# A change to a kernel

A Trainium2 kernel in Tile. Each change is traced through the code before it is run; then its result is given, and at the end why.

## The inputs

From the reference program:

~~~python
D_MODEL = 2048
BATCH = 1
SEQ = 512
DEPTH = 1
RNN_WIDTH = D_MODEL
RNN_BLOCKS = 16
CONV_WIDTH = 4
RG_C = 8.0
N_HEADS = 16
HEAD_DIM = D_MODEL // N_HEADS
KV_RANK = 512
IDX_HEADS = 16
IDX_DIM = 64
TOPK_MAX = 256
Q_BLOCK = 128
PEER_HEADS = 8
PEER_KEYS = 128
PEER_EXPERTS = PEER_KEYS * PEER_KEYS
PEER_QDIM = 256
PEER_TOPK = 16
PEER_CHUNK = 128
EPS = 1e-6
SPLITS = (RNN_WIDTH, N_HEADS * HEAD_DIM, KV_RANK, IDX_HEADS * IDX_DIM, IDX_DIM, IDX_HEADS, D_MODEL, D_MODEL)
IN_WIDTH = sum(SPLITS)
kernel_name = "hybrid_rglru_dsa_peer"
_drawn_inputs = setup_inputs
def setup_inputs(seed: int = 0) -> dict:
    key = jax.random.key(seed)
    ks = jax.random.split(key, 24)
    f32 = jnp.float32
    nrm = lambda k, shape, scale: jax.random.normal(k, shape, f32) * scale
    gain = lambda k, shape: 1.0 + 0.05 * jax.random.normal(k, shape, f32)
    bw = RNN_WIDTH // RNN_BLOCKS
    a_c = jax.random.uniform(ks[9], (DEPTH, RNN_WIDTH), f32, 0.9, 0.999)
    a = a_c ** (1.0 / RG_C)
    rg_lambda = jnp.log(a) - jnp.log1p(-a)
    return {
        "x": nrm(ks[0], (BATCH, SEQ, D_MODEL), 1.0),
        "norm_mix_g": gain(ks[1], (DEPTH, D_MODEL)),
        "w_in": nrm(ks[2], (DEPTH, D_MODEL, IN_WIDTH), D_MODEL ** -0.5),
        "conv_w": nrm(ks[3], (DEPTH, CONV_WIDTH, RNN_WIDTH), CONV_WIDTH ** -0.5),
        "conv_b": nrm(ks[4], (DEPTH, RNN_WIDTH), 0.02),
        "rg_wa": nrm(ks[5], (DEPTH, RNN_BLOCKS, bw, bw), bw ** -0.5),
        "rg_ba": nrm(ks[6], (DEPTH, RNN_WIDTH), 0.1),
        "rg_wx": nrm(ks[7], (DEPTH, RNN_BLOCKS, bw, bw), bw ** -0.5),
        "rg_bx": nrm(ks[8], (DEPTH, RNN_WIDTH), 0.1),
        "rg_lambda": rg_lambda,
        "kv_norm_g": gain(ks[10], (DEPTH, KV_RANK)),
        "w_uk": nrm(ks[11], (DEPTH, N_HEADS, KV_RANK, HEAD_DIM), KV_RANK ** -0.5),
        "w_uv": nrm(ks[12], (DEPTH, N_HEADS, KV_RANK, HEAD_DIM), KV_RANK ** -0.5),
        "idx_ln_g": gain(ks[13], (DEPTH, IDX_DIM)),
        "idx_ln_b": nrm(ks[14], (DEPTH, IDX_DIM), 0.02),
        "w_o": nrm(ks[15], (DEPTH, D_MODEL, D_MODEL), D_MODEL ** -0.5),
        "norm_ffn_g": gain(ks[16], (DEPTH, D_MODEL)),
        "peer_wq": nrm(ks[17], (DEPTH, D_MODEL, PEER_HEADS * PEER_QDIM), D_MODEL ** -0.5),
        "peer_keys1": nrm(ks[18], (DEPTH, PEER_KEYS, PEER_QDIM // 2), (PEER_QDIM // 2) ** -0.5),
        "peer_keys2": nrm(ks[19], (DEPTH, PEER_KEYS, PEER_QDIM // 2), (PEER_QDIM // 2) ** -0.5),
        "peer_u": nrm(ks[20], (DEPTH, PEER_EXPERTS, D_MODEL), D_MODEL ** -0.5),
        "peer_v": nrm(ks[21], (DEPTH, PEER_EXPERTS, D_MODEL), PEER_HEADS ** -0.5),
        "norm_final_g": gain(ks[22], (D_MODEL,)),
    }
def setup_inputs(seed=0):
    import zlib
    import numpy as np
    out = dict(_drawn_inputs(seed))
    spreads = {}
    factors = {'rg_ba': 3.35, 'kv_norm_g': 3.354, 'idx_ln_g': 2.763, 'idx_ln_b': 4.143, 'rg_bx': 4.19}
    for name, (base, spread) in spreads.items():
        noise = np.random.default_rng([zlib.crc32(name.encode()), seed]).standard_normal(out[name].shape)
        drawn = base * np.exp(spread * noise) if base else spread * noise
        out[name] = __import__('jax').numpy.asarray(drawn.astype(out[name].dtype))
    for name, factor in factors.items():
        out[name] = (out[name] * factor).astype(out[name].dtype)
    return out
~~~

## The kernel

This version passes the check below. Parts that the changes do not touch are left out, as marked.

~~~python
from collections import deque
from contextlib import ExitStack
import concourse.bass as bass
import concourse.tile as tile
from concourse import mybir
from concourse.masks import make_identity
F32 = mybir.dt.float32
F32R = mybir.dt.float32r
U32 = mybir.dt.uint32
BF16 = mybir.dt.bfloat16
AF = mybir.ActivationFunctionType
OP = mybir.AluOpType
AX = mybir.AxisListType
S = 512
# ... lines 15 to 23 stand in the diff
E_CONST = 2.718281828459045
BLOCKS = ((0, 0, 1, 16), (16, 1, 3, 8), (40, 4, 4, 4), (56, 8, 8, 1))
def bcast_row(ap, n):
    return bass.AP(tensor=ap.tensor, offset=ap.offset, ap=[[0, 128], [1, n]])
class Pieces:
    def __init__(self, nc, raws, parts, plan, split, load_ahead, split_ahead):
        self.nc, self.raws, self.parts, self.plan, self.split = nc, raws, parts, plan, split
        self.la, self.sa = load_ahead, split_ahead
        self.raw, self.out = {}, {}
        self.loaded = self.done = self.cur = 0
        self.after = {}
        self.extra = None
    def load_to(self, n):
# ... lines 37 to 43 stand in the diff
            for f in self.after.pop(self.loaded, ()):
                f()
            self.loaded += 1
    def split_to(self, n):
        while self.done < min(n, len(self.plan)):
            self.load_to(self.done + 1)
            r, w = self.raw.pop(self.done)
            hi = self.parts.tile([128, 1024], F32R, name="whi")
            lo = self.parts.tile([128, 1024], F32R, name="wlo")
            self.split(hi[:, :w], lo[:, :w], r[:, :w], self.plan[self.done][2])
            self.out[self.done] = (hi, lo)
            self.done += 1
    def next(self, key, ahead=None):
        assert self.plan[self.cur][0] == key, (self.plan[self.cur][0], key)
        i = self.cur
        self.cur += 1
        self.load_to(i + 1)
        self.split_to(i + 1 + (self.sa if ahead is None else ahead))
        self.load_to(i + 1 + self.la)
        return self.out.pop(i)
def program(tc, a, out):
# ... lines 65 to 67 left out
    def pool(stack, name, bufs=1, **kw):
        return stack.enter_context(tc.tile_pool(name=name, bufs=bufs, reuse_waits="tile", **kw))
# ... lines 70 to 72 left out
    big2 = pool(wide, "big2", side="right")
    raws = pool(root, "raws", 3)
# ... lines 75 to 84 left out
        (lo_eng or nc.vector).tensor_tensor(out=lo, in0=src, in1=hi.bitcast(F32), op=OP.subtract)
    plan = []
    V, G = nc.vector, nc.gpsimd
    for kp in range(KT):
        plan.append((("nat", kp), a["wnat"][:, kp], V))
    def plan_col(name, c, eng=V):
        for hf in range(2):
            plan.append(((name, c, hf), a[name][c, hf], eng))
    for c in range(40):
        plan_col("wt", c)
    for hd in range(16):
        plan_col("wt", 40 + 2 * hd)
        if hd % 2 == 0:
            for j in range(2):
                plan.append((("wukv", hd // 2, j), a["wukv"][hd // 2, j], V))
        plan_col("wt", 41 + 2 * hd)
    for n in range(4):
        for kp in range(8):
# ... lines 103 to 112 stand in the diff
        i0 = max(i for k, i in order if k == "u") + 1
        order += [("u", i) for i in range(i0, min(i0 + n, 128))]
    for kind, i in order:
        if kind == "u":
            for hf in range(2):
                plan.append((("u", i, hf), a["ut"][i, hf], G if i < GT0 else V))
        else:
            for pc in range(KT):
                plan.append((("v", i, pc), a["vt"][i, pc], V))
    W = Pieces(nc, raws, parts, plan, split, 5, 2)
    bg = deque()
    def step(n):
        if callable(n):
            n()
            return
        for _ in range(min(n, len(bg))):
            bg.popleft()()
    def flush():
# ... lines 131 to 135 left out
    def col_tile(name, c, xh, xl, p=None, fill=1, t0=0, mid=None):
        p = acc() if p is None else p
        for hf in range(2):
            whi, wlo = W.next((name, c, hf))
            for j in range(8):
                k = hf * 8 + j
                cs = slice(j * 128, (j + 1) * 128)
# ... lines 143 to 147 left out
    ident = consts.tile([128, 128], F32, name="ident")
    half = consts.tile([128, 1], F32, name="half")
    def rstd(v_out, ss, n, scale):
        nc.vector.tensor_scalar(v_out, ss, scale, EPS, op0=OP.mult, op1=OP.add)
        nc.gpsimd.tensor_tensor(out=v_out, in0=v_out, in1=half.to_broadcast([128, n]), op=OP.pow)
    def to_T(nat, th, tl, t, psum=tmp):
        for q in range(KT // 4):
            p = psum()
            for j in range(4):
                k = q * 4 + j
                nc.tensor.transpose(p[:, j * 128:(j + 1) * 128], nat[:, k * 128:(k + 1) * 128], ident)
            sl = (slice(None), slice(q * 4, q * 4 + 4), slice(t * 128, (t + 1) * 128))
            split(th[sl], tl[sl], p.rearrange("p (k t) -> p k t", k=4))
    xg = big.tile([128, KT, S], F32, name="xg", tag="M")
    xn = big2.tile([128, NT, D], F32, name="xn", tag="Tl")
    fst = ExitStack()
    fp = pool(fst, "fp")
    st = ExitStack()
    ixp = pool(st, "ixp")
    nat = pool(st, "nat")
    st0 = ExitStack()
    np_ = pool(st0, "norm", 3)
    H = {}
    rs = nat.tile([128, NT], F32, name="rs")
    gT = nat.tile([128, KT], F32, name="gmT")
    dr0 = pool(st, "dr0", space=bass.MemoryType.DRAM)
# ... lines 174 to 180 left out
    W.after = {0: [load_xt(1, 2)], 1: [load_xt(2, 4)], 2: [load_xt(4, 6), load_xn(0)], 3: [load_xn(1)],
               4: [load_xt(6, 8)], 5: [load_xn(2)], 6: [load_xt(8, 10)], 7: [load_xn(3)], 8: [load_xt(10, 12)],
               10: [load_xt(12, 14)], 11: [load_xt(14, 16)]}
    W.load_to(1)
    make_identity(nc, ident)
    nc.vector.memset(half, -0.5)
# ... lines 187 to 191 left out
    X = {}
# ... lines 193 to 195 left out
    def x_piece(k):
# ... lines 197 to 199 left out
        X[k] = xh, xl
    def x_stat(t):
        nc.scalar.activation(xn[:, t], xn[:, t], AF.Square, accum_out=rs[:, t:t + 1])
    def x_rstd():
        rsB = X["rs"] = nat.tile([128, S], F32, name="rsB", tag="zr")
        rstd(rs, rs, NT, 1.0 / D)
        nc.sync.dma_start(rsd.rearrange("(t p) -> p t", p=128), rs)
        nc.sync.dma_start(rsB, bass.AP(tensor=rsd.tensor, offset=rsd.offset, ap=[[0, 128], [1, S]]))
    def h_scale(k):
        if 0 <= k < KT:
            nc.vector.tensor_tensor(out=xg[:, k], in0=xg[:, k], in1=X["rs"], op=OP.mult)
# ... lines 211 to 226 left out
    W.split_to(1)
    x_gain(1)
    x_piece(1)
    W.split_to(2)
# ... lines 231 to 237 left out
    def load_consts():
        nc.sync.dma_start(kvg, bcast_row(a["kvg"], 512))
        nc.sync.dma_start(ig, bcast_row(a["idxg"], 64))
        nc.sync.dma_start(ib, bcast_row(a["idxb"], 64))
        nc.sync.dma_start(chan, a["chan"])
    W.after[13] = [load_consts]
    CW, CB, BA, BX, LAM = 0, 4, 5, 6, 7
# ... lines 245 to 248 left out
    def softplus0():
# ... lines 250 to 253 left out
        nc.gpsimd.tensor_tensor(out=lt[:, 1], in0=ebase.to_broadcast([128, 16]), in1=lt[:, 0], op=OP.pow)
    def softplus1():
        nc.vector.tensor_scalar(lt[:, 2], lt[:, 1], 2.0, None, op0=OP.add)
# ... lines 257 to 260 left out
        for k in range(8, -1, -1):
            nc.gpsimd.tensor_mul(lt[:, 4], lt[:, 4], lt[:, 3])
            nc.gpsimd.tensor_scalar(lt[:, 4], lt[:, 4], 1.0 / (2 * k + 1), None, op0=OP.add)
        nc.gpsimd.tensor_mul(lt[:, 4], lt[:, 4], lt[:, 2])
    def softplus2():
        nc.vector.tensor_scalar(lt[:, 5], chan[:, LAM], -1.0, 0.0, op0=OP.mult, op1=OP.max)
        nc.vector.scalar_tensor_tensor(sp[:, 0], lt[:, 4], 2.0, lt[:, 5], op0=OP.mult, op1=OP.add)
# ... lines 268 to 275 left out
    def nat_mm(kp, t, w):
        sl = slice(t * 128, (t + 1) * 128)
        for j in range(2):
            c = slice(j * 296, (j + 1) * 296)
            mm3(pk[t][j][:, :296], X[kp][0][:, sl], X[kp][1][:, sl], w[0][:, c], w[1][:, c], kp == 0, kp == KT - 1)
    HP0 = 9
    for kp in range(KT - 1):
        w = W.next(("nat", kp))
# ... lines 284 to 300 left out
    w14, w15 = w, W.next(("nat", KT - 1))
    for t in range(NT):
        nat_mm(KT - 2, t, w14)
        nat_mm(KT - 1, t, w15)
        nc.scalar.activation(nts[:, t, :296], pk[t][0][:, :296], AF.Copy, scale=rs[:, t:t + 1])
# ... lines 306 to 315 left out
    def kv_sq():
        nc.vector.tensor_scalar(wi, nts[:, :, 576:592], 2.0 ** -5, None, op0=OP.mult)
        nc.vector.tensor_reduce(out=ns[:, 1], in_=KI, axis=AX.X, op=OP.add)
        sq = nat.tile([128, 512], F32, name="sq")
        for t in range(NT):
            nc.scalar.activation(sq, CN[:, t], AF.Square, accum_out=ns[:, 0, t:t + 1])
        nc.vector.tensor_scalar(ns[:, 1], ns[:, 1], -1.0 / 64, None, op0=OP.mult)
        nc.vector.tensor_tensor(out=KI, in0=KI, in1=ns[:, 1, :, None].to_broadcast(B64), op=OP.add)
        nc.vector.tensor_tensor(out=k2[:, :, 1], in0=KI, in1=KI, op=OP.mult)
        nc.vector.tensor_reduce(out=ns[:, 2], in_=k2[:, :, 1], axis=AX.X, op=OP.add)
        rstd(ns[:, 2], ns[:, 2], NT, 1.0 / 64)
        rstd(ns[:, 0], ns[:, 0], NT, 1.0 / 512)
    def kv_ln():
        nc.vector.tensor_tensor(out=KI, in0=KI, in1=ns[:, 2, :, None].to_broadcast(B64), op=OP.mult)
        nc.vector.tensor_tensor(out=KI, in0=KI, in1=ig[:, None, :].to_broadcast(B64), op=OP.mult)
        for j in range(2):
            nc.vector.tensor_tensor(out=k2[:, :, j], in0=KI, in1=ib[:, None, :].to_broadcast(B64), op=OP.add)
# ... lines 333 to 335 left out
    def kv_T(t):
        sl = slice(t * 128, (t + 1) * 128)
        p = tmp()
        for j in range(4):
            nc.tensor.transpose(p[:, j * 128:(j + 1) * 128], CN[:, t, j * 128:(j + 1) * 128], ident)
        split(cTh[:, :, sl], cTl[:, :, sl], p.rearrange("p (k t) -> p k t", k=4))
        p2 = tmp()
        nc.tensor.transpose(p2[:, :128], k2[:, t].rearrange("p a d -> p (a d)"), ident)
        nc.scalar.copy(kH[:, sl], p2[:, :128])
        for e, r in enumerate((slice(0, 64), slice(64, 128))):
            nc.vector.tensor_tensor(out=kL[e][r, sl], in0=p2[r, :128], in1=kH[r, sl].bitcast(F32), op=OP.subtract)
    def scores(c, q):
        for i in range(1, NT):
            sl = slice((i - 1) * 128, i * 128)
            n = (i + 1) * 128
            for e in range(2):
# ... lines 352 to 355 left out
                r = ixp.tile([128, S], F32, name="r", bufs=2)
# ... lines 357 to 359 left out
                else:
                    nc.vector.scalar_tensor_tensor(mask[i], r[:, :n], wi[:, i, hd:hd + 1], mask[i],
                                                   op0=OP.mult, op1=OP.add)
    bg.extend([lambda: None, kv_sq, lambda: (kv_ln(), kv_rms()), lambda: (kv_T(0), kv_T(1)),
               lambda: (kv_T(2), kv_T(3))])
    wait = deque()
    for c in range(8):
        p = col_tile("wt", c, hTh, hTl, fill=1, t0=128)
        q = [ixp.tile([128, S - 128], F32R, name=f"qi{e}", bufs=3) for e in range(2)]
        ql = ixp.tile([128, S - 128], F32R, name="qil", bufs=2)
        h0, h1 = slice(0, 64), slice(64, 128)
# ... lines 371 to 376 left out
        if len(wait) > 1 or c > 2:
            scores(*wait.popleft())
        wait.append((c, q))
# ... lines 380 to 396 left out
    sel = deque([select] + [top8] * 16 + [selected])
    RP = {}
    def rt(name, w=S, dt=F32, bufs=1):
        return RP["p"].tile([128, w], dt, name=name, bufs=bufs)
    def rnn_in(n, pxr):
# ... lines 402 to 407 left out
        xc = rt("xc", bufs=2)
        nc.scalar.activation(xc, xb[:, 1:1 + S], AF.Identity, bias=chan[:, CB, n:n + 1],
                             scale=chan[:, CW, n:n + 1])
        for i in range(1, 4):
            nc.vector.scalar_tensor_tensor(xc, xb[:, 1 + i:1 + i + S], chan[:, CW + i, n:n + 1], xc,
                                           op0=OP.mult, op1=OP.add)
# ... lines 414 to 418 left out
    def rnn_gates(n, xc, xch, xcl, gwh, gwl, pgr):
# ... lines 420 to 424 left out
        def s1():
            nc.scalar.activation(thr, pr, AF.Tanh, bias=hb[:, 0, n:n + 1], scale=0.5)
            nc.scalar.activation(thi, pi, AF.Tanh, bias=hb[:, 1, n:n + 1], scale=0.5)
            nc.scalar.activation(thg, pgr, AF.Tanh, scale=0.5)
        def s2():
            nc.scalar.activation(e, thr, AF.Exp, bias=sp[:, 2, n:n + 1], scale=sp[:, 2, n:n + 1])
            nc.scalar.activation(T, thr, AF.Tanh, bias=sp[:, 1, n:n + 1], scale=sp[:, 1, n:n + 1])
            nc.vector.scalar_tensor_tensor(u, thi, 1.0, xc, op0=OP.add, op1=OP.mult)
            nc.vector.tensor_scalar(e, e, 0.5, 0.5, op0=OP.mult, op1=OP.add)
        def s3():
            nc.vector.scalar_tensor_tensor(av, T, 1.0, e, op0=OP.add, op1=OP.mult)
            nc.vector.scalar_tensor_tensor(av, av, 2.0, e, op0=OP.subtract, op1=OP.mult)
            nc.scalar.activation(T, T, AF.Sqrt)
        def s4():
            nc.vector.scalar_tensor_tensor(T, T, -1.0, av, op0=OP.mult, op1=OP.mult)
            nc.vector.tensor_scalar(av, av, -2.0, -1.0, op0=OP.mult, op1=OP.add)
            nc.vector.tensor_mul(u, u, T)
            nc.vector.tensor_tensor_scan(out=h, data0=av, data1=u, initial=0.0, op0=OP.mult, op1=OP.add)
            nc.vector.scalar_tensor_tensor(mixed[:, n], thg, 1.0, h, op0=OP.add, op1=OP.mult)
        bg.extend([s1, s2, s3, s4])
    pend = None
    for n in range(16):
        pxr = col_tile("wt", 8 + 2 * n, hTh, hTl, fill=1)
        if n == 0:
            while wait:
                scores(*wait.popleft())
            st.close()
# ... lines 452 to 459 left out
        for _ in range(2):
            if sel:
                bg.append(sel.popleft())
# ... lines 463 to 465 left out
    def qk_softmax(hd, qh, ql, kh, kl):
# ... lines 467 to 469 left out
        for i in range(NT):
            n = (i + 1) * 128
            m = max(n, 256)
            sl = slice(i * 128, (i + 1) * 128)
            pl = acc() if e and i < 2 else tmp()
            mm3(pl[:, :m], qh[:, sl], ql[:, sl], kh[:, e, :m], kl[:, e, :m], True, True)
            P = ap_.tile([128, n], F32, name=f"P{i}")
            sm = ap_.tile([128, 3], F32, name="sm", bufs=4)
            nc.vector.tensor_tensor_reduce(out=P, in0=pl[:, :n], in1=mask[i], scale=-(128 ** -0.5),
                                           scalar=3e38, op0=OP.add, op1=OP.min, accum_out=sm[:, 0:1])
            nc.scalar.activation(P, P, AF.Exp, bias=sm[:, 0:1], scale=-1.0, accum_out=sm[:, 1:2])
            Ps.append(P)
            SM.append(sm)
# ... lines 483 to 487 left out
    def p_T(Ps):
        PTh, PTl = AP_["PT"]
        for i in range(NT):
            n = (i + 1) * 128
            pt = tmp()
            for k in range(i + 1):
                nc.tensor.transpose(pt[:, k * 128:(k + 1) * 128], Ps[i][:, k * 128:(k + 1) * 128], ident)
# ... lines 495 to 497 left out
            split(dst(PTh), dst(PTl), pt[:, :n].rearrange("p (k q) -> p k q", q=128))
    def o_T(hd, vh, vl, thg):
# ... lines 500 to 502 left out
        for k in range(4):
            q0 = min(k * 128, 256)
            cs = slice(k * 384 + q0, k * 384 + S)
            vs = slice(e * 128, (e + 1) * 128)
            mm3(po[:, q0:], vh[:, k, vs], vl[:, k, vs], PTh[:, cs], PTl[:, cs], k == 0, k == 3)
        nc.vector.scalar_tensor_tensor(thg, thg, 1.0, po, op0=OP.add, op1=OP.mult)
        nc.gpsimd.tensor_tensor(out=mixed[:, hd], in0=mixed[:, hd], in1=thg, op=OP.add)
    last = None
    for hd in range(16):
        p = col_tile("wt", 40 + 2 * hd, hTh, hTl, fill=3)
        if hd == 0:
            while sel:
                bg.append(sel.popleft())
            flush()
            st2.close()
            st = ExitStack()
            ap_ = AP_["p"] = pool(st, "ap")
# ... lines 520 to 529 left out
        if hd % 2 == 0:
            ukh, ukl = W.next(("wukv", hd // 2, 0))
            kh = ap_.tile([128, 2, S], F32R, name="kh")
            kl = ap_.tile([128, 2, S], F32R, name="kl")
            for e in range(2):
                p = acc()
                for c in range(4):
                    cs = slice(c * 256 + e * 128, c * 256 + e * 128 + 128)
# ... lines 538 to 542 left out
            uvh, uvl = W.next(("wukv", hd // 2, 1))
            vh = ap_.tile([128, 4, 256], F32R, name="vh")
            vl = ap_.tile([128, 4, 256], F32R, name="vl")
            for t2 in range(2):
                p = acc()
                for t in range(2):
                    sl = slice((t2 * 2 + t) * 128, (t2 * 2 + t + 1) * 128)
                    for c in range(4):
                        cs = slice(c * 256, c * 256 + 256)
# ... lines 552 to 557 left out
        pg = col_tile("wt", 41 + 2 * hd, hTh, hTl, fill=3)
        thg = ap_.tile([128, S], F32, name="athg", bufs=2)
        nc.scalar.activation(thg, pg, AF.Tanh, scale=0.5)
        last = ((hd, vh, vl), Ps, thg)
    p_T(last[1])
    mTh = big2.tile([128, KT, S], F32R, name="mTh", tag="Th")
    mTl = big2.tile([128, KT, S], F32R, name="mTl", tag="Tl")
    for k in range(2):
        split(mTh[:, k], mTl[:, k], mixed[:, k])
    o_T(*last[0], last[2])
    for k in range(2, KT):
        split(mTh[:, k], mTl[:, k], mixed[:, k])
    st.close()
    fst.close()
    pe = ExitStack()
    dp = pool(pe, "dp")
    h2g = dp.tile([128, D], F32, name="h2g")
    ss = dp.tile([128, NT, 4], F32, name="ss2")
# ... lines 576 to 586 stand in the diff
    gf = xp.tile([128, D], F32, name="gf", bufs=1)
    nc.gpsimd.dma_start(gf, bcast_row(a["gffn"], D))
    rs4 = dp.tile([128, NT], F32, name="rs4")
    def h2_rstd(t):
        rs = rs4[:, t:t + 1]
        nc.gpsimd.tensor_scalar(rs, ss[:, t, 3:], 1.0 / D, rs, op0=OP.mult, op1=OP.add)
        nc.gpsimd.tensor_tensor(out=rs, in0=rs, in1=half, op=OP.pow)
    for t in range(NT):
        H[t] = h2g if t == 0 else xp.tile([128, D], F32, name="h2n", bufs=3)
    def h2_nat(t):
        a1, a2, a3 = slice(0, 1024), slice(1024, 1536), slice(1536, 2048)
        nc.scalar.activation(H[t][:, a1], H[t][:, a1], AF.Copy, scale=rs4[:, t:t + 1])
        nc.vector.tensor_scalar(H[t][:, a2], H[t][:, a2], rs4[:, t:t + 1], None, op0=OP.mult)
# ... lines 600 to 607 stand in the diff
        XS = []
        for t in range(NT):
            xs = xp.tile([128, 512], F32, name="xs")
            nc.sync.dma_start(xs, a["x"][t * 128:(t + 1) * 128, ns])
            XS.append(xs)
        def wo_mm(t, kp, whi, wlo):
            sl = slice(t * 128, (t + 1) * 128)
            for j in range(2):
                k = kp * 2 + j
                c = slice(j * 512, (j + 1) * 512)
                mm3(pa[t], mTh[:, k, sl], mTl[:, k, sl], whi[:, c], wlo[:, c], k == 0, k == KT - 1)
        def x1_out(t):
            X1[t] = x1A[:, ns] if t == 0 else xp.tile([128, 512], F32, name="x1t")
            nc.vector.scalar_tensor_tensor(X1[t], pa[t], 0.5, XS[t], op0=OP.mult, op1=OP.add)
            nc.scalar.activation(XS[t], X1[t], AF.Square, accum_out=ss[:, t, n:n + 1])
            if t:
                nc.gpsimd.dma_start(x1d[(t - 1) * 128:t * 128, ns], X1[t])
        late_ = 2 if n == 3 else 0
        for kp in range(8 - late_):
            w = W.next(("wo", n, kp))
            for t in range(NT):
                wo_mm(t, kp, *w)
        if late_:
            h2h, h2l = mTh, mTl
            ws = [W.next(("wo", n, 8 - late_ + j), 2 - j) for j in range(late_)]
            for t in range(NT):
# ... lines 634 to 637 left out
                if t >= 2:
                    to_T(H.pop(t - 2), h2h, h2l, t - 2, acc)
                h2_nat(t)
        else:
            for t in range(NT):
                x1_out(t)
            for t in range(NT):
                nc.vector.tensor_tensor(out=H[t][:, ns], in0=X1[t], in1=gf[:, ns], op=OP.mult)
        if n == 2:
            nc.vector.tensor_reduce(out=rs4, in_=ss[:, :, :3], axis=AX.X, op=OP.add)
            nc.vector.tensor_scalar(rs4, rs4, 1.0 / D, EPS, op0=OP.mult, op1=OP.add)
    p0 = acc()
    w0 = [W.next(("wq", 0, hf), 1 - hf) for hf in range(2)]
    def wq0(t0):
        for k in range(KT):
            cs = slice(k % 8 * 128, k % 8 * 128 + 128)
            mm3(p0[:, t0:t0 + 256], w0[k // 8][0][:, cs], w0[k // 8][1][:, cs], h2h[:, k, t0:t0 + 256],
                h2l[:, k, t0:t0 + 256], k == 0, k == KT - 1)
    to_T(H.pop(2), h2h, h2l, 2)
    wq0(0)
    to_T(H.pop(3), h2h, h2l, 3)
    W.split_to(W.cur + 1)
    wq0(256)
    xsp.close()
    NLO = 8192 // ND - KT
    hc = pool(pe, "hc")
    h2m = big.tile([128, 8192], F32R, name="h2m", tag="M")
    h2r = hc.tile([128, KT - NLO, ND], F32R, name="h2r")
    h2v = h2m[:, :(KT + NLO) * ND].rearrange("p (k t) -> p k t", t=ND)
    def dense(k):
# ... lines 668 to 675 stand in the diff
    rowno = kx.tile([128, 16, 16], BF16, name="rowno")
    nc.gpsimd.iota(rowno, pattern=[[1, 16], [0, 16]], base=0, channel_multiplier=0,
                   allow_small_or_imprecise_dtypes=True)
    iota = kx.tile([128, 128], F32, name="iota")
    nc.gpsimd.iota(iota, pattern=[[1, 128]], base=0, channel_multiplier=0, allow_small_or_imprecise_dtypes=True)
    idx = kx.tile([128, 2, NT, 8, 16], F32, name="idx")
    ga = kx.tile([128, NT, 8, 16], F32, name="ga")
    tk = pool(tks, "tk")
    bgb = deque()
    def wq_fill():
        for _ in range(4):
            if bg:
                bg.popleft()()
            if bgb:
                bgb.popleft()()
    B4 = [128, NT, 16, 16]
    def key_scores(c, qT):
        pss = tmp()
        for t in range(NT):
            nc.tensor.matmul(pss[:, t * 128:(t + 1) * 128], qT[:, t * 128:(t + 1) * 128], kT[:, c % 2],
                             start=True, stop=True)
        sc = tk.tile([128, NT, 128], F32, name="sc", bufs=2)
        nc.scalar.copy(sc, pss.rearrange("p (t k) -> p t k", t=NT))
        hd, hf = divmod(c, 2)
        if hf == 0:
            key_scores.v = tk.tile([128, 2, NT, 16], F32, name="v12", bufs=2)
            key_scores.i = tk.tile([128, 2, NT, 16], U32, name="i12", bufs=2)
        v12, i12 = key_scores.v, key_scores.i
        for r in range(2):
            s8 = slice(r * 8, r * 8 + 8)
# ... lines 706 to 716 left out
        if hf == 1:
            bg.append(lambda: merge(hd, v12, i12))
    def merge(hd, v12, i12):
        i12f = tk.tile([128, 2, NT, 16], BF16, name="i12f", bufs=2)
        cand = tk.tile([128, NT, 64], F32, name="cand", bufs=2)
        tv = tk.tile([128, NT, 16], F32, name="tv", bufs=2)
        tp = tk.tile([128, NT, 16], U32, name="tp", bufs=2)
        def c1():
            for o, a0, na, nb in BLOCKS:
                B = [128, NT, na, nb]
                nc.vector.tensor_tensor(out=cand[:, :, o:o + na * nb].rearrange("p t (a b) -> p t a b", a=na),
                                        in0=v12[:, 0, :, a0:a0 + na, None].to_broadcast(B),
                                        in1=v12[:, 1, :, None, :nb].to_broadcast(B), op=OP.add)
            nc.scalar.copy(i12f, i12)
        bgb.append(c1)
        cd = [cand[:, t] for t in range(NT)]
        for r in range(2):
            s8 = slice(r * 8, r * 8 + 8)
# ... lines 735 to 745 left out
        xi = tk.tile([128, 2, NT, 16], U32, name="xi")
        xf = tk.tile([128, 4, NT, 16], F32, name="xf")
        abf = tk.tile([128, 2, NT, 16], BF16, name="abf", bufs=2)
        gs = tk.tile([128, NT], F32, name="gs")
        gh = ga[:, :, hd]
        def d1():
# ... lines 752 to 758 left out
            nc.vector.scalar_tensor_tensor(xf[:, 0], xi[:, 0], -11.0, xi[:, 1], op0=OP.add, op1=OP.add)
            nc.vector.tensor_tensor(out=xf[:, 0], in0=xf[:, 0], in1=xf[:, 1], op=OP.add)
            nc.vector.tensor_scalar(xf[:, 1], xf[:, 0], 8.0, 8.0, op0=OP.mult, op1=OP.add)
            nc.vector.tensor_scalar(xf[:, 2], xf[:, 0], 4.0, 24.0, op0=OP.mult, op1=OP.add)
# ... lines 763 to 771 left out
                                    in1=rowno[:, None].to_broadcast(B4), op=OP.is_equal)
            (nc.vector if hd == 7 else nc.gpsimd).tensor_tensor(
                out=eqs[hf], in0=eqs[hf], in1=i12f[:, hf, :, :, None].to_broadcast(B4), op=OP.mult)
        def d3():
            nc.vector.tensor_reduce(out=gs, in_=gh, axis=AX.X, op=OP.add)
            nc.vector.reciprocal(gs, gs)
            nc.vector.tensor_tensor(out=gh, in0=gh, in1=gs[:, :, None].to_broadcast([128, NT, 16]), op=OP.mult)
        def d4(hf):
            nc.vector.tensor_reduce(out=idx[:, hf, :, hd], in_=eqs[hf].rearrange("p t e s -> p t s e"),
                                    axis=AX.X, op=OP.add)
        bgb.extend([d1, lambda: d2(0), lambda: d2(1), d3, lambda: d4(0), lambda: d4(1)])
    prev = None
    for c in range(16):
        p = col_tile("wq", c, h2h, h2l, fill=wq_fill) if c else p0
        if prev:
            key_scores(*prev)
        qT = tk.tile([128, S], F32, name="pqT", bufs=2)
        nc.scalar.copy(qT, p)
# ... lines 790 to 796 stand in the diff
    def u_tile(i, fill, mid=None):
        p = pw.tile([128, 512], F32, name="pw")
        for hf in range(2):
            whi, wlo = W.next(("u", i, hf))
            for j in range(8):
                k = hf * 8 + j
                cs = slice(j * 128, (j + 1) * 128)
                mm3(p[:, :ND], whi[:, cs], wlo[:, cs], *dense(k), k == 0, k == KT - 1)
                if mid and j % 2:
                    mid()
            step(fill)
        z = ep["z"].tile([128, ND], F32, name="z")
        nc.scalar.activation(z, p[:, :ND], AF.Gelu)
        if i < NZ:
            nc.scalar.dma_start(zd[i], z)
        else:
            ZR[i] = z
    def load_g(g):
        gi = GI[g] = ep["zp"].tile([128, NCH, 8, CH], F32, name="gi")
        nc.sync.dma_start(gi, gd[:, :, g * 8:g * 8 + 8].rearrange("c p i t -> p c i t"))
    def load_z(i):
        if i < NZ:
            z = ZR[i] = ep["z"].tile([128, ND], F32, name="z")
            nc.sync.dma_start(z, zd[i])
    def make_a(i):
        z = ZR.pop(i)
        zv = z.rearrange("p (c t) -> p c t", c=NCH)
        nc.vector.tensor_tensor(out=zv, in0=zv, in1=GI[i // 8][:, :, i % 8], op=OP.mult)
        ah = ep["zp"].tile([128, ND], F32R, name="ah", bufs=9)
        al = ep["zp"].tile([128, ND], F32R, name="al", bufs=9)
        split(ah, al, z)
        AR[i] = (ah, al)
    RES = {}
    def v_piece(g, pc):
        whi, wlo = W.next(("v", g, pc))
        res = pc % 4 == 3
        if res and g == 0:
            RES[pc] = pr.tile([128, 512], F32, name=f"pr{pc // 4}")
        p = RES[pc] if res else pw.tile([128, 512], F32, name="pw")
        for i in range(8):
            cs = slice(i * 128, i * 128 + 128)
            ah, al = AR[g * 8 + i]
            mm3(p[:, :ND], whi[:, cs], wlo[:, cs], ah, al, i == 0 and (not res or g == 0),
                i == 7 and (not res or g == NG - 1))
        yo = yT[:, pc // 4 * 3 + pc % 4] if not res else None
        if res and g == NG - 1:
            yo = RES[pc] = ep["z"].tile([128, ND], F32, name="z")
            nc.scalar.copy(yo, p[:, :ND])
        elif not res and g == 0:
            nc.scalar.copy(yo, p[:, :ND])
        elif not res:
            nc.vector.tensor_tensor(out=yo, in0=yo, in1=p[:, :ND], op=OP.add)
    early = ExitStack()
    def gT_prep(t):
        srcs = [idx[:, 0, t], idx[:, 1, t], ga[:, t]]
        pt = pgp.tile([128, 512], F32, name="pg")
        for j, s in enumerate(srcs):
            nc.tensor.transpose(pt[:, j * 128:(j + 1) * 128], s.rearrange("p h s -> p (h s)"), ident)
        o = ep["p"].tile([128, 3, 128], F32, name="gT", bufs=2)
        nc.scalar.copy(o, pt[:, :384].rearrange("p (a t) -> p a t", a=3))
        return o
    def g_batch(tok):
        c, b = divmod(tok - T0, CH)
        if b == 0:
            ep["stg"] = ep["p"].tile([128, 128, CH], F32, name="stg", bufs=2)
        stg = ep["stg"]
        if "gT" not in ep or tok % 128 == 0:
            ep["gT"] = gT_prep(tok // 128)
        iT = ep["gT"]
        j0 = tok % 128
        e1 = ep["p"].tile([128, 4, 128], F32, name="e1", bufs=3)
        e2 = ep["p"].tile([128, 4, 128], F32, name="e2", bufs=3)
# ... lines 869 to 875 left out
        P = []
        def mm():
# ... lines 878 to 880 left out
            P.append(p.rearrange("p (t i) -> p i t", t=4))
        def copy():
            nc.scalar.copy(stg[:, :, b:b + 4], P[0])
            if b + 4 == CH:
# ... lines 885 to 889 left out
    pw = pool(vps, "pw", 4, space=bass.MemoryType.PSUM)
    pgs = ExitStack()
    pgp = pool(pgs, "pgp", 3, space=bass.MemoryType.PSUM)
    GRATE = 0.5
    late = ExitStack()
    lp = pool(late, "late", side="right")
    zs = ExitStack()
    ep = {"z": pool(zs, "zearly", 2, side="right")}
    u_tile(0, wq_fill)
    u_tile(1, wq_fill)
    flush()
    while bgb:
        bgb.popleft()()
    exf = tk.tile([128, 128], F32, name="exf")
    ex1 = tk.tile([128, 128], U32, name="ex1")
    def expert(dst, t):
        nc.vector.scalar_tensor_tensor(exf, idx[:, 0, t].rearrange("p h s -> p (h s)"), 128.0,
                                       idx[:, 1, t].rearrange("p h s -> p (h s)"), op0=OP.mult, op1=OP.add)
        nc.vector.tensor_copy(dst, exf)
# ... lines 909 to 933 stand in the diff
            kind, w, s = seq[st_["issued"]]
            r = lp.tile([128, D], F32, name="rows", bufs=3)
            nc.gpsimd.indirect_dma_start(out=r, out_offset=None, in_=a[kind],
                                         in_offset=bass.IndirectOffsetOnAxis(ap=SETS[w][0][:, s:s + 1], axis=0))
            rows[st_["issued"]] = r
            st_["issued"] += 1
# ... lines 940 to 946 stand in the diff
            nc.vector.scalar_tensor_tensor(r, r, 1.0, hg, op0=OP.mult, op1=OP.mult, accum_out=zg[:, s:s + 1])
            if s % GS == GS - 1:
                sl = slice(s + 1 - GS, s + 1)
                nc.scalar.activation(zg[:, sl], zg[:, sl], AF.Gelu)
                nc.gpsimd.tensor_tensor(out=zg[:, sl], in0=zg[:, sl], in1=gs[:, sl], op=OP.mult)
        else:
            nc.vector.scalar_tensor_tensor(y, r, zg[:, s:s + 1], y, op0=OP.mult, op1=OP.add)
        st_["used"] += 1
    def gather(rate):
        st_["credit"] += rate
        while st_["credit"] >= 1 and st_["used"] < len(seq):
            st_["credit"] -= 1
            use()
    RG = 0.3
    def gather_g():
# ... lines 962 to 968 stand in the diff
    def g_mid():
        slot[0] += GRATE
        if slot[0] < 1:
            return
        slot[0] -= 1
        for steps in list(todo):
            steps.pop()()
        if todo and not todo[0]:
            todo.popleft()
        if toks:
            todo.append(g_batch(toks.popleft()))
    i = GT0
    while toks or todo:
        u_tile(i, gather_g, g_mid)
        i += 1
    pgs.close()
    pr = pool(vps, "pr", space=bass.MemoryType.PSUM)
    early.close()
    kxs.close()
    zs.close()
    ev = ExitStack()
# ... lines 990 to 1016 stand in the diff
            group = n + 1
            if n == NG - 1:
                break
            for pc in range(KT):
                if pc == 2:
                    load_g(n + 1)
                if pc == 9:
                    for j in range(8):
                        load_z(n * 8 + 8 + j)
                v_piece(n, pc)
# ... lines 1027 to 1088 stand in the diff
    ev.close()
    late.close()
    vps.close()
    pe.close()
    root.close()
def layout(inp):
    import numpy as np
    f = {k: np.asarray(v) for k, v in inp.items()}
    c = np.ascontiguousarray
    def tiles(w):
        n = w.shape[1] // 128
        return w.reshape(2, 8, 128, n, 128).transpose(3, 0, 2, 1, 4).reshape(n, 2, 128, 1024)
    w = f["w_in"][0]
    o = np.cumsum([0, 2048, 2048, 512, 1024, 64, 16, 2048, 2048])
    xr, q, ckv, qi, ki, wi, gr, ga = [w[:, o[i]:o[i + 1]] for i in range(8)]
    inter = lambda p, r: np.stack([tiles(p), tiles(r)], 1).reshape(32, 2, 128, 1024)
    d = {}
    d["x"] = c(f["x"][0])
    d["xt"] = c(f["x"][0].T.reshape(16, 128, 512).transpose(1, 0, 2))
    d["g_mix"] = c(f["norm_mix_g"][0].reshape(16, 128).T)
    d["wt"] = c(np.concatenate([tiles(qi), inter(xr, gr), inter(q, ga)], 0))
# ... lines 1110 to 1121 left out
    d["keysT"] = c(np.stack([f["peer_keys1"][0].T, f["peer_keys2"][0].T], 1))
# ... lines 1123 to 1126 left out
    d["gfin"] = c(f["norm_final_g"])
    return d
def kernel(**inputs):
# ... lines 1130 to 1135 left out
    for name, arr in data.items():
        arrays[f"in_{name}"] = arr
        aps[name] = nc.dram_tensor(f"in_{name}", arr.shape, mybir.dt.from_np(arr.dtype), kind="ExternalInput").ap()
    out = nc.dram_tensor("out_y", (S, D), F32, kind="ExternalOutput").ap()
# ... lines 1140 to 1142 left out
    return r.results[0]["out_y"].reshape(1, S, D)
~~~

## The check

Each version is built for the chip and then run in the instruction-level simulator with its race detector on. The run must end, and the outputs must be finite and agree with the reference within bounds. A version can fail by a data race, a semaphore race, a deadlock, NaN or inf, wrong values, a read of memory that it has not written, or a refusal by the build. The simulator fills memory that was never written with NaN and refuses most reads of bytes that still belong to an earlier tile. Tile gives a tile its slot at its first write; tiles of one tag take their slots in the order in which the code first writes them, while other ready work may be reordered; a deadlock over slots is found when the kernel is built.

## Change 1, to the kernel above

~~~diff
--- before.py
+++ after.py
@@ -15,9 +15,11 @@
 D = 2048
 KT = D // 128
 NT = S // 128
-R = 32
-T0 = 128 + R
+SETR = (32,)
+T0 = 128 + sum(SETR)
 ND = S - T0
+CH = 32
+NRAW2 = 1
 EPS = 1e-6
 NEG = -1e30
 SENT = -3e38
@@ -37,7 +39,7 @@
         while self.loaded < min(n, len(self.plan)):
             key, src, eng = self.plan[self.loaded]
             w = src.shape[-1]
-            pool_ = self.extra if self.extra and self.loaded % 4 == 3 else self.raws
+            pool_ = self.extra if self.extra and self.loaded % (3 + NRAW2) > 2 else self.raws
             r = pool_.tile([128, 1024], F32, name="raw")
             self.nc.sync.dma_start(r[:, :w], src)
             self.raw[self.loaded] = (r, w)
@@ -103,10 +105,11 @@
             plan.append((("wo", n, kp), a["wo"][n, kp], V))
     for c in range(16):
         plan_col("wq", c, G if c else V)
-    GT0 = 3
+    GT0 = 5
+    U0 = 34
     NG = 16
-    NZ = 38
-    order = [("u", i) for i in range(32)]
+    NZ = U0 + 6
+    order = [("u", i) for i in range(U0)]
     for g in range(NG):
         order.append(("v", g))
         n = 2 if g < 3 else 3 if g == 3 else 8
@@ -576,11 +579,14 @@
     ex = dp.tile([128, 128], U32, name="ex")
     ga0 = dp.tile([128, 128], F32, name="ga0")
     h2gB = dp.tile([128, D], F32, name="h2gB")
-    exB = dp.tile([128, R], U32, name="exB")
-    gaB = dp.tile([128, R], F32, name="gaB")
+    exB = [dp.tile([128, R], U32, name=f"ex{w}") for w, R in enumerate(SETR)]
+    gaB = [dp.tile([128, R], F32, name=f"ga{w}") for w, R in enumerate(SETR)]
+    kT = dp.tile([128, 2, 128], F32, name="kT")
+    nc.gpsimd.dma_start(kT, a["keysT"])
     x1A = dp.tile([128, D], F32, name="x1A")
     dram = pool(pe, "dram", space=bass.MemoryType.DRAM)
     x1d = dram.tile([S - 128, D], F32, name="x1d")
+    h2d = dram.tile([T0 - 128, D], F32, name="h2d")
     X1 = {}
     xsp = ExitStack()
     xp = pool(xsp, "xp", 4)
@@ -600,8 +606,7 @@
         nc.vector.scalar_tensor_tensor(H[t][:, a3], X1[t], rs4[:, t:t + 1], gf[:, a3],
                                        op0=OP.mult, op1=OP.mult)
         if t == 1:
-            for q in range(128 // R):
-                nc.gpsimd.dma_start(h2gB[q * R:(q + 1) * R], H[1][:R])
+            nc.gpsimd.dma_start(h2d, H[1][:T0 - 128])
     for n in range(4):
         ns = slice(n * 512, (n + 1) * 512)
         pa = [tmp() if n % 2 else acc() for t in range(NT)]
@@ -668,8 +673,6 @@
         return h2v[:, k], h2v[:, KT + k] if k < NLO else h2r[:, k - NLO]
     kxs, tks = ExitStack(), ExitStack()
     kx = pool(kxs, "kx")
-    kT = kx.tile([128, 2, 128], F32, name="kT")
-    nc.sync.dma_start(kT, a["keysT"])
     nc.gpsimd.dma_start(h2v[:, :KT], h2h[:, :, T0:])
     nc.gpsimd.dma_start(h2v[:, KT:], h2l[:, :NLO, T0:])
     nc.gpsimd.dma_start(h2r, h2l[:, NLO:, T0:])
@@ -790,7 +793,6 @@
         prev = (c, qT)
     vps = ExitStack()
     zd = dram.tile([NZ, 128, ND], F32, name="zd")
-    CH = 32
     NCH = ND // CH
     gd = dram.tile([NCH, 128, 128, CH], F32, name="gd")
     ZR, AR, GI = {}, {}, {}
@@ -909,25 +911,45 @@
     expert(ex, 0)
     nc.vector.tensor_copy(ga0, ga[:, 0].rearrange("p h s -> p (h s)"))
     expert(ex1, 1)
-    for q in range(128 // R):
-        ps_, ss_ = slice(q * R, (q + 1) * R), slice(q * R, (q + 1) * R)
-        nc.gpsimd.dma_start(exB[ps_], ex1[:R, ss_])
-        nc.gpsimd.dma_start(gaB[ps_], ga[:R, 1].rearrange("p h s -> p (h s)")[:, ss_])
+    for i in range(2, GT0):
+        u_tile(i, 0)
+    r0 = 0
+    for w, R in enumerate(SETR):
+        for q in range(128 // R):
+            ps_, ss_ = slice(q * R, (q + 1) * R), slice(q * R, (q + 1) * R)
+            nc.gpsimd.dma_start(exB[w][ps_], ex1[r0:r0 + R, ss_])
+            nc.gpsimd.dma_start(gaB[w][ps_], ga[r0:r0 + R, 1].rearrange("p h s -> p (h s)")[:, ss_])
+        r0 += R
     tks.close()
     ep["p"] = pool(early, "early")
     GS = 16
     yB = lp.tile([128, D], F32, name="yB")
-    nc.gpsimd.memset(yB, 0.0)
-    nc.gpsimd.dma_start(yB[:R], x1d[:R])
     zgA = lp.tile([128, 128], F32, name="zgA")
-    zgB = lp.tile([128, R], F32, name="zgB")
-    SETS = ((ex, h2g, ga0, zgA, x1A), (exB, h2gB, gaB, zgB, yB))
-    blocks = [(0, s) for s in range(0, 128, GS)] + [(1, s) for s in range(0, R, GS)]
+    zgB = [lp.tile([128, R], F32, name=f"zg{w}") for w, R in enumerate(SETR)]
+    SETS = [(ex, h2g, ga0, zgA, x1A, 128, 0)]
+    for w, R in enumerate(SETR):
+        SETS.append((exB[w], h2gB, gaB[w], zgB[w], (yB, h2gB)[w], R, 128 + sum(SETR[:w])))
+    blocks = []
+    for w, st in enumerate(SETS):
+        n = st[0].shape[1]
+        blocks += [(w, s) for s in range(0, n, GS)]
+    def set_input(w):
+        _, hg, _, _, _, R, row = SETS[w]
+        for q in range(128 // R):
+            nc.gpsimd.dma_start(hg[q * R:(q + 1) * R], h2d[row - 128:row - 128 + R])
+    def set_sum(w):
+        _, _, _, _, y, R, row = SETS[w]
+        nc.gpsimd.memset(y, 0.0)
+        nc.gpsimd.dma_start(y[:R], x1d[row - 128:row - 128 + R])
     seq = []
     for j in range(len(blocks) + 1):
         for kind, b in (("u", j), ("v", j - 1)):
             if 0 <= b < len(blocks):
                 seq += [(kind, blocks[b][0], blocks[b][1] + s) for s in range(GS)]
+    before = {0: [lambda: set_input(1), lambda: set_sum(1)]}
+    if len(SETS) > 2:
+        before[seq.index(("u", 1, SETR[0] - 1)) + 1] = [lambda: set_input(2)]
+        before[seq.index(("u", 2, SETR[1] - 1)) + 1] = [lambda: set_sum(2)]
     rows, st_ = {}, {"issued": 0, "used": 0, "credit": -1.5}
     def issue(n):
         while st_["issued"] < min(n, len(seq)):
@@ -940,7 +962,9 @@
     def use():
         k = st_["used"]
         kind, w, s = seq[k]
-        _, hg, gs, zg, y = SETS[w]
+        _, hg, gs, zg, y, _, _ = SETS[w]
+        for f in before.pop(k, ()):
+            f()
         issue(k + 3)
         r = rows.pop(k)
         if kind == "u":
@@ -962,7 +986,6 @@
         gather(RG)
     def gather_v():
         gather(rate)
-    u_tile(2, 0)
     issue(2)
     toks = deque(range(T0, S, 4))
     todo, slot = deque(), [0]
@@ -990,27 +1013,92 @@
     ep["zp"] = pool(ev, "zp", side="right")
     ep["z"] = pool(ev, "z", 8, side="right")
     yT = ep["zp"].tile([128, 12, ND], F32, name="yT")
-    W.extra = pool(ev, "raw2", side="right")
+    W.extra = pool(ev, "raw2", NRAW2, side="right")
     made = [0]
+    gl = h2g
+    CHK = [(T0 + c * 128, min(128, ND - c * 128)) for c in range((ND + 127) // 128)]
+    NS = len(SETS)
+    fs = lp.tile([128, NS + len(CHK), 4], F32, name="fs")
+    rf = lp.tile([128, NS + len(CHK)], F32, name="rf")
+    XD = []
+    side = deque((w, st[4], st[5], st[6]) for w, st in enumerate(SETS))
+    def side_load():
+        nc.gpsimd.dma_start(gl, bcast_row(a["gfin"], D))
+        for _, y, R, _ in list(side)[1:]:
+            n = 64
+            while n >= R:
+                x = lp.tile([128, D], F32, name="rows", bufs=3)
+                nc.gpsimd.dma_start(x[:n], y[n:2 * n])
+                nc.vector.tensor_tensor(out=y[:n], in0=y[:n], in1=x[:n], op=OP.add)
+                n //= 2
+        for row, P in CHK:
+            x = lp.tile([128, D], F32, name="rows", bufs=3)
+            nc.gpsimd.dma_start(x[:P], x1d[row - 128:row - 128 + P])
+            XD.append(x)
+    def side_out():
+        w = side.popleft()
+        for d in range(4):
+            normed(*w[:3], d)
+        final_out(*w)
+    def normed(w, X, P, d):
+        ds_ = slice(d * 512, (d + 1) * 512)
+        r = rf[:P, w:w + 1]
+        sq = ep["z"].tile([128, ND], F32, name="z")[:, :256].bitcast(BF16)
+        nc.scalar.activation(sq[:P], X[:P, ds_], AF.Square, accum_out=fs[:P, w, d:d + 1])
+        if d == 3:
+            nc.vector.tensor_scalar(r, fs[:P, w, 3:], 1.0 / D, r, op0=OP.mult, op1=OP.add)
+            nc.gpsimd.tensor_tensor(out=r, in0=r, in1=half[:P], op=OP.pow)
+        nc.vector.tensor_tensor(out=X[:P, ds_], in0=X[:P, ds_], in1=gl[:P, ds_], op=OP.mult)
+        if d == 2:
+            nc.vector.tensor_reduce(out=r, in_=fs[:P, w, :3], axis=AX.X, op=OP.add)
+            nc.vector.tensor_scalar(r, r, 1.0 / D, EPS, op0=OP.mult, op1=OP.add)
+    def final_out(w, X, P, row):
+        r = rf[:P, w:w + 1]
+        a0, a1 = slice(0, 1024), slice(1024, D)
+        nc.vector.tensor_scalar(X[:P, a0], X[:P, a0], r, None, op0=OP.mult)
+        nc.scalar.activation(X[:P, a1], X[:P, a1], AF.Copy, scale=r)
+        for a_ in (a0, a1):
+            nc.sync.dma_start(out[row:row + P, a_], X[:P, a_])
+    def quarter(d):
+        ds_ = slice(d * 512, (d + 1) * 512)
+        for c, (row, P) in enumerate(CHK):
+            pt = pw.tile([128, 512], F32, name="pw")
+            for j in range(4):
+                y = RES[d * 4 + 3] if j == 3 else yT[:, d * 3 + j]
+                nc.tensor.transpose(pt[:P, j * 128:(j + 1) * 128], y[:, c * 128:c * 128 + P], ident)
+            nc.vector.tensor_tensor(out=XD[c][:P, ds_], in0=XD[c][:P, ds_], in1=pt[:P], op=OP.add)
+            if d < 3:
+                normed(NS + c, XD[c], P, d)
+        if d == 3:
+            for c, (row, P) in enumerate(CHK):
+                normed(NS + c, XD[c], P, d)
+            for c, (row, P) in enumerate(CHK):
+                final_out(NS + c, XD[c], P, row)
     def make_some(n, stop):
         while n and made[0] < stop and made[0] in ZR:
             make_a(made[0])
             made[0] += 1
             n -= 1
     group = 0
-    assert i < 30
+    assert i < U0 - 2
     rate = (len(seq) - st_["used"]) / (2 * (124 - i) + KT * (NG - 1))
     for kind, n in order[i:]:
         if kind == "u":
-            if n == 29:
+            if n == U0 - 3:
                 load_g(0)
-            if n == 30:
+            if n == U0 - 2:
                 for j in range(8):
                     load_z(j)
             def fill():
                 gather_v()
-                make_some(2, min((group + 1) * 8, n))
+                make_some(3 if n < NZ else 1, min((group + 1) * 8, n))
             u_tile(n, fill)
+            if n == 124:
+                while st_["used"] < len(seq):
+                    use()
+                side_load()
+            if n > 124 and side:
+                side_out()
         else:
             make_some(8, n * 8 + 8)
             assert made[0] >= n * 8 + 8
@@ -1027,62 +1115,10 @@
                 step(gather_v)
             for j in range(8):
                 AR.pop(n * 8 + j)
-    while st_["used"] < len(seq):
-        use()
-    gl = h2g
-    nc.gpsimd.dma_start(gl, bcast_row(a["gfin"], D))
-    CHK = [(T0 + c * 128, min(128, ND - c * 128)) for c in range((ND + 127) // 128)]
-    fs = lp.tile([128, 2 + len(CHK), 4], F32, name="fs")
-    rf = lp.tile([128, 2 + len(CHK)], F32, name="rf")
-    n = 64
-    while n >= R:
-        nc.gpsimd.dma_start(h2gB[:n], yB[n:2 * n])
-        nc.vector.tensor_tensor(out=yB[:n], in0=yB[:n], in1=h2gB[:n], op=OP.add)
-        n //= 2
-    def normed(w, X, P, d):
-        ds_ = slice(d * 512, (d + 1) * 512)
-        r = rf[:P, w:w + 1]
-        sq = ep["zp"].tile([128, 512], BF16, name="sq")
-        nc.scalar.activation(sq[:P], X[:P, ds_], AF.Square, accum_out=fs[:P, w, d:d + 1])
-        nc.vector.tensor_tensor(out=X[:P, ds_], in0=X[:P, ds_], in1=gl[:P, ds_], op=OP.mult)
-        if d == 2:
-            nc.vector.tensor_reduce(out=r, in_=fs[:P, w, :3], axis=AX.X, op=OP.add)
-            nc.vector.tensor_scalar(r, r, 1.0 / D, EPS, op0=OP.mult, op1=OP.add)
-        if d == 3:
-            nc.gpsimd.tensor_scalar(r, fs[:P, w, 3:], 1.0 / D, r, op0=OP.mult, op1=OP.add)
-            nc.gpsimd.tensor_tensor(out=r, in0=r, in1=half[:P], op=OP.pow)
-    def final_out(w, X, P, row):
-        r = rf[:P, w:w + 1]
-        a0, a1 = slice(0, 1024), slice(1024, D)
-        nc.vector.tensor_scalar(X[:P, a0], X[:P, a0], r, None, op0=OP.mult)
-        nc.scalar.activation(X[:P, a1], X[:P, a1], AF.Copy, scale=r)
-        for a_ in (a0, a1):
-            nc.sync.dma_start(out[row:row + P, a_], X[:P, a_])
-    XD = []
-    for row, P in CHK:
-        x = lp.tile([128, D], F32, name="rows", bufs=3)
-        nc.gpsimd.dma_start(x[:P], x1d[row - 128:row - 128 + P])
-        XD.append(x)
-    side = deque([(0, x1A, 128, 0), (1, yB, R, 128)])
-    def quarter(d):
-        for c, (row, P) in enumerate(CHK):
-            pt = pw.tile([128, 512], F32, name="pw")
-            for j in range(4):
-                y = RES[d * 4 + 3] if j == 3 else yT[:, d * 3 + j]
-                nc.tensor.transpose(pt[:P, j * 128:(j + 1) * 128], y[:, c * 128:c * 128 + P], ident)
-            ds_ = slice(d * 512, (d + 1) * 512)
-            nc.vector.tensor_tensor(out=XD[c][:P, ds_], in0=XD[c][:P, ds_], in1=pt[:P], op=OP.add)
-            normed(2 + c, XD[c], P, d)
-            if d == 3:
-                final_out(2 + c, XD[c], P, row)
+    assert not side
     g = NG - 1
     for pc in range(KT):
         v_piece(g, pc)
-        if pc in (0, 5):
-            w = side.popleft()
-            for d in range(4):
-                normed(*w[:3], d)
-            final_out(*w)
         if pc % 4 == 0 and pc:
             quarter(pc // 4 - 1)
     quarter(3)
~~~

### Trace

1. Hunks in order.
- Constants: `SETR = (32,)`, T0 = 160, ND = 352, `CH = 32` moved up, `NRAW2 = 1`.
- `load_to`: the `extra` test becomes `loaded % 4 > 2`.
- Plan: GT0 3→5, U0 = 34, NZ 38→40, first u run 32→34.
- `dp`: exB, gaB become lists of [128,32]; `kT` moves into `dp`, loaded by gpsimd; DRAM `h2d` [32, 2048].
- `h2_nat(1)`: `H[1][:32]` goes to `h2d` instead of `h2gB`.
- `kT` leaves `kx`; `CH` line removed.
- `u_tile(2..4, 0)` run before `tks.close()`; SETS rebuilt; `set_input`, `set_sum` deferred through `before`.
- `use()` runs the hooks; the lone `u_tile(2, 0)` goes.
- Tail functions move ahead of the main loop; `sq` comes from tag "z"; `side_load` after u 124, `side_out` after later u tiles; `normed` and `quarter` reordered.
- Old tail removed; `assert not side`.

2. Constants. `% 4 > 2` equals `% 4 == 3`; bufs 1 as before. `kT` is written once by DMA and read in `key_scores` afterwards; `dp` grows by 1 KiB, `kx` shrinks by the same. Closed.

3. Plan order. u 0..33, v0; then n = 2 for g 0..2 gives u 34-35, 36-37, 38-39; n = 3 at g = 3 gives u 40-42; n = 8 from g = 4: after vg the last u is 42 + 8(g-3). After v13 it is 122; after v14, 123..127 (clipped at 128); then v15. Does group g have its eight a tiles? v1 needs 8..15, v4 needs 32..39 (done before v3), v5 needs 40..47 (last u 50), v14 needs 112..119 (122), v15 needs 127. `load_z` for group 4 at v3, pc 9, reads `zd[32..39]`; u 39 was written before v3, and NZ = 40 sizes `zd` for it. All satisfied.

4. Plan consumption. u0, u1, then u2..4, then `i = GT0` = 5. Keys match. `u_tile(i, 0)` uses `ep["z"]` (zearly), spills to `zd`; `step(0)` does nothing.

5. `assert i < U0 - 2`. 88 token batches, `g_mid` 8 times per tile at 0.5: 4 slots per tile, 22 tiles, plus drain slots. With three steps per batch (`one_hot`, `mm`, `copy`; the return is left out) the last batch, appended at slot 88, ends at slot 91, in tile 23. Passing code: 3 + 23 = 26 < 30. New: 5 + 23 = 28 < 32. Both sides moved by 2, so the margin is unchanged. `load_g(0)` at n = 31, `load_z(0..7)` at n = 32: `zd[0..7]` long written.

6. Slots of tag "z" (8 bufs) around the start. u 31 spills, u 32 writes a z and spills, but `load_z(0..7)` is coded at n = 32 before `u_tile(32)`: eight tiles take all eight slots. Does u 32's z get one? `fill` runs inside `u_tile` before the Gelu: `make_some(3, min(8, 32))` twice makes a0..a5, whose `split` releases the z tiles. "ah"/"al" have 9 bufs, eight used. u 33 makes 6, 7. No cycle.

7. Making rate for n ≥ 40: one per fill, two per tile, old rate four. Trace v3: pc 9 loads z32..39, eight slots, held. group = 4. u40: makes 32, 33, then z40 has a slot. ah slots: group 3's a tiles are released by v3's matmuls, which precede. u41: 34, 35; u42: 36, 37; v4 makes 38, 39. Live: z40..42. u43 (group 5, stop min(48, n)): makes 40, 41; u44: 42, 43; u45: 44; then one per tile; u48 makes 47; z48, 49, 50 stay. Steady state holds at most three or four live z. Last: z120..122 live; u123 makes 120, 121; u124 makes 122, 123; u125..127 make 124..126; v15 entry makes 127. `assert made[0] >= 128` holds.

8. `h2d`, `h2gB`, `yB`. `h2d` is written in `h2_nat(1)` after the scaling of `H[1]`, at the point where the old copies stood. `before[0]` fires at the first `use()`: four DMAs fill `h2gB[0:32]`, `[32:64]`, `[64:96]`, `[96:128]` from `h2d[0:32]` (row 128 - 128 = 0). `set_sum(1)` memsets `yB`, then DMAs `x1d[0:32]` on top; Tile tracks the write-after-write. First reads of set 1 come at blocks 8 and 9, much later. `(yB, h2gB)[0]` is `yB`. The `len(SETS) > 2` branch is dead.

9. Name reuse. `for w, st in enumerate(SETS)` rebinds `st` and `n`; `st` was closed earlier and is not used in the printed lines after. In the deque generator `st` is local. `R` is no longer global; every printed use binds it locally. Left-out lines cannot be checked for `R`.

10. `gl = h2g` overwrite. `side_load` follows `while used < len(seq): use()`, so all 320 uses, including every read of `h2g` as `hg`, are traced before the DMA; write-after-read is ordered by Tile. Later `gather_v` calls stop at `used < len(seq)`. Rate denominator: fills up to 124, consistent.

11. "rows" slots (3 bufs). After all uses every gather row is released. Fold: n = 64, x takes `y[64:128]`, add into `y[:64]`; n = 32, x takes `y[32:64]`, add into `y[:32]`. Both inputs start at partition 0; only `x[:n]` is read. Both tiles are released by their adds. CHK = (160,128), (288,128), (416,96): three XD tiles hold all three slots until the end; no further "rows" tile is requested. `x1d` rows 32..160, 160..288, 288..384 lie inside 384.

12. `side_out`. n = 125 pops set 0 (x1A, 128, row 0), n = 126 pops set 1 (yB, 32, row 128), so `assert not side` holds. `normed(*w[:3], d)` matches (w, X, P). `fs` has 5 columns: 0, 1 for sides, 2..4 for chunks, as before.

13. New `sq`. `[128,352]` F32 sliced to 256 columns, bitcast BF16, gives 512 elements over 1024 bytes, offset 0: matches `ds_`. Written by ScalarE, never read, so released after the write. In the u 125 and 126 phase one z is live. In the tail, `RES[3, 7, 11, 15]` take z slots, at most four live; four remain for `sq`. RES[3] is released by `quarter(0)`'s transposes, which need no later z tile. Order: `sq` in `quarter(d)` waits on the add from `pt`, whose transposes read RES[4d+3], coded earlier. No cycle.

14. `normed` arithmetic. d = 2 sets r = sum of three / D + EPS. d = 3: Square writes `fs[...,3]`, then r = fs3 / D + r on VectorE with immediate plus pointer scalar, fp32, same start partition; r is both scalar and output of one [P,1] instruction, legal as per-partition operand. Pow on GpSimd in SBUF. The Square reads X before the `gl` multiply writes it; Tile orders the pair. In `quarter(3)` all adds come first, then `normed`, then `final_out`. `pt[:P]` is the only PSUM input. Output rows 0-127, 128-159, 160-511 are all covered.

15. Space. `sq` leaves `zp` (1 KiB less); `fs`, `rf` stay in `lp`. `kT` now lives through the late phase, +1 KiB, offset on total by `sq`. During the `xp` phase `dp` is 1 KiB larger; the total cannot be formed from the printed lines. PSUM: `pw` 4 banks, unchanged use.

16. Weighing. No certain fault was found. The riskiest new accesses are the overwrite of `h2g` mid-loop, closed by the draining `while` before `side_load()`, and `sq` in the eight-slot "z" tag, closed by the live count of at most four. The 1 KiB of `kT` leaves a small chance of a space refusal. The version is expected to pass.

Verdict before the run: it passes the check (chance of passing: 80 in 100).

### Result

The version deadlocked.

~~~text
DeadlockException: Deadlock detected!
Tile ga0_8668 (needed by I-12254, InstDMACopy from kernel.py::921) is waiting for a slot of tag 'ga0' (without tag= or offset=, a tile's tag is its name) of pool 'dp' (bufs=1); all of that tag's slots are held by ga0_8665.
Tile raw_12334 (needed by I-12335, InstDMACopy from kernel.py::44) is waiting for a slot of tag 'raw' (without tag= or offset=, a tile's tag is its name) of pool 'raws' (bufs=3); all of that tag's slots are held by raw_12194, raw_12224, raw_12281.
If the tiles on a line above must be live at the same time, raise bufs= for their tag or give some of them another tag.
  line 1176, in kernel: with tile.TileContext(nc) as tc:
~~~

## Trying a fix

The message says that tile `ga0_8668`, tag 'ga0' of pool 'dp' with bufs=1, waits for a slot that `ga0_8665` holds. Two tiles of that pool therefore bear the name "ga0". The first is `ga0 = dp.tile([128, 128], F32, name="ga0")`. The second comes from the changed line `gaB = [dp.tile([128, R], F32, name=f"ga{w}") ...]`, which at w = 0 formats to "ga0". A DMA into `gaB[0]` needs the one slot while `ga0` is still to be read as the gates `gs` of set 0. The uses of set 0 stand behind that DMA on the gpsimd queue, so the slot cannot come free; the raw tiles of the second message line are likely held up behind it. A repair can give `gaB` a tag of its own. The names "ex0" and "zg0" meet no printed tile, yet `f"ex{w}"` sits beside "ex" and "ex1", so `exB` is renamed alike.

~~~diff
--- before.py
+++ after.py
@@ -580,6 +580,6 @@
     ga0 = dp.tile([128, 128], F32, name="ga0")
     h2gB = dp.tile([128, D], F32, name="h2gB")
-    exB = [dp.tile([128, R], U32, name=f"ex{w}") for w, R in enumerate(SETR)]
-    gaB = [dp.tile([128, R], F32, name=f"ga{w}") for w, R in enumerate(SETR)]
+    exB = [dp.tile([128, R], U32, name=f"exB{w}") for w, R in enumerate(SETR)]
+    gaB = [dp.tile([128, R], F32, name=f"gaB{w}") for w, R in enumerate(SETR)]
     kT = dp.tile([128, 2, 128], F32, name="kT")
     nc.gpsimd.dma_start(kT, a["keysT"])
~~~

With the tags "gaB0" and "exB0" each tile of `dp` has its own slot, so the DMA into `gaB[0]` no longer waits for the slot that `ga0` holds. The pool grows by 128 bytes a partition against the failing version, the same as the passing one held for `gaB`; `kT` adds 1 KiB in `dp`. A space refusal or a second deadlock in the reordered tail, which the first one hid, remains possible but less likely than a pass. Chance of passing: 82 in 100.

The patched version passed the check.

The run confirms that the two renamed lines end the deadlock and that no second fault shows in the simulator; the patched version was not run on a chip. The patch cures the fault and gives up no part of the change. Whether the `exB` rename was needed was not tested alone, and the printed names call for none: `ex1` is a tile of `tk`, not of `dp`. No other printed name needs mending. That the raw tiles were held up by the same stall was a guess, marked as likely. That the order of the gpsimd queue keeps the slot from coming free was inferred too: the message names the waiting tile and the holder, not what the holder's last read waits for.

## Why change 1 failed

The rule that decides the case is the one that the message itself states: without `tag=` or `offset=`, a tile's tag is its name, and the tag's slots are shared within one pool. The last read of the first holder is the GpSimd multiply by `gs[:, sl]` that ends block 7 of set 0; it stands in `use()`, traced after the DMA, and depends on gathers issued from the same queue. Before the change the literal name "gaB" kept the two tiles apart.

On a chip. The build stops while the instructions are being ordered, so no program exists and nothing reaches a chip.

The trace in hindsight. No step evaluated the new names. Step 1 recorded "`dp`: exB, gaB become lists of [128,32]" and omitted the changed `name=` arguments, so the tags never became a question. Step 9, titled "Name reuse", checked only the Python variables `st`, `n` and `R`. Slots were counted for "z", "ah"/"al" and "rows", never for the bufs=1 tags of `dp`. In the changed code `name="ga0"` stands three lines above `name=f"ga{w}"`, and `SETS[0]` shows that `ga0` stays live through the gathers. Step 16's "No certain fault was found" followed from that gap; the patched version changes nothing but names and passes.

To carry over. When a change builds tile names from a format string, expand each name for the actual index values and compare it with every other name in the same pool. Tiles whose names match share the slots of one tag, which deadlocks if more of them must be live together than the tag has bufs; with bufs=1, two are enough.
